# A change to a kernel

A Trainium2 kernel in raw Bass. Each change is traced through the code before it is run; then its result is given, and at the end why.

## The inputs

From the reference program:

~~~python
D_MODEL = 1024
BATCH = 1
SEQ = 256
DEPTH = 1
HEAD_DIM = 64
N_HEADS_MOBA = 8
N_HEADS_SB = 8
W_MOBA = N_HEADS_MOBA * HEAD_DIM
W_SB = N_HEADS_SB * HEAD_DIM
MOBA_BLOCK = 256
MOBA_TOPK = 3
Q_CHUNK = 128
PEER_HEADS = 8
PEER_NKEYS = 128
PEER_N_EXPERTS = PEER_NKEYS * PEER_NKEYS
PEER_QDIM = 256
PEER_HALF = PEER_QDIM // 2
PEER_TOPK = 16
PEER_TOK_CHUNK = 128
RMS_EPS = 1e-6
IN_SPLITS = [W_MOBA, W_MOBA, W_MOBA, W_SB, W_SB, W_SB, D_MODEL, D_MODEL]
IN_WIDTH = sum(IN_SPLITS)
DEPTH_2 = 2
GRID_W = 64
CTX_LEN = 256
N_MIXERS = 3
FFN_HIDDEN = -(-8 * D_MODEL // (3 * 256)) * 256
CONV_WIDTH = 3
MLA_HEADS = D_MODEL // 64
MLA_Q_LORA = 3 * D_MODEL // 4
MLA_KV_LORA = D_MODEL // 4
MLA_NOPE = 64
MLA_ROPE = 32
MLA_V = 64
DIFF_HEADS = 8
DIFF_HEAD_DIM = D_MODEL // (2 * DIFF_HEADS)
ROPE_THETA = 10000.0
NORM_EPS = 1e-6
Q_BLOCK = 128
_drawn_inputs = setup_inputs
def setup_inputs(seed=0):
    out = dict(first_inputs(seed))
    for name, value in second_inputs(seed + 1).items():
        if name != "x":
            out[name + "_2"] = value
    return out
def setup_inputs(seed=0):
    import zlib
    import numpy as np
    out = dict(_drawn_inputs(seed))
    spreads = {}
    factors = {'norm1_g': 3.566,
     'norm2_g': 2.682,
     'final_norm_g': 4.859,
     'ctx_2': 4.269,
     'norm_mix_g_2': 4.061,
     'norm_ffn_g_2': 19.633,
     'conv_b_2': 32.649,
     'mla_q_norm_g_2': 31.418,
     'mla_kv_norm_g_2': 42.054,
     'mla_qn_nope_g_2': 41.968,
     'mla_qn_rope_g_2': 64.0,
     'mla_kn_nope_g_2': 51.268,
     'mla_kn_rope_g_2': 52.587}
    for name, (base, spread) in spreads.items():
        noise = np.random.default_rng([zlib.crc32(name.encode()), seed]).standard_normal(out[name].shape)
        drawn = base * np.exp(spread * noise) if base else spread * noise
        out[name] = jnp.asarray(drawn.astype(out[name].dtype))
    for name, factor in factors.items():
        out[name] = (out[name] * factor).astype(out[name].dtype)
    return out
~~~

## The kernel

This version passes the check below. Parts that the changes do not touch are left out, as marked.

~~~python
from contextlib import ExitStack
import numpy as np
import concourse.bass as bass
from concourse import mybir
P = 128
T = 256
D = 1024
KD = D // P
HID = 2816
KH = HID // P
HEADS = 8
DH = 64
# ... lines 13 to 19 left out
BANKS = 4
# ... lines 21 to 49 left out
EARLY = [("qkv", 0)]
for _s in range(1, FIRST):
    EARLY += [("qkv", _s)] + mod_turns(_s - 1)
for _s in range(HALVES + 3):
    EARLY += mod_turns(beat_mods(_s)[0])
    if _s in BEAT:
        EARLY.append(chunk_name(BEAT[_s]))
    EARLY += mod_turns(beat_mods(_s)[1])
    if _s >= 4 and _s % 2 == 0:
        EARLY.append(("pair", (_s - 4) // 2))
    if 2 <= _s < HALVES + 2:
        EARLY.append(("turn", _s - 2))
# ... lines 62 to 98 left out
PEER += [("peer_scores", _g) for _g in range(3, 8)]
MIXES = [("turn_ctx", _g) for _g in range(4)] + [("mix", 0), ("mixnorm_ctx", 0), ("mix", 1), ("mix", 2), ("mix", 3)]
CONV_OUTS = [("conv_out_lat", 0), ("mixnorm1_ctx", 0)] + [("conv_out_lat", _s) for _s in range(1, 4)]
# ... lines 102 to 108 stand in the diff
          + layer0("ctx", [("conv_in_ctx", 12, 12)])
          + layer0("lat", [("mixnorm_lat", 0, 1), ("conv_in_lat", 12, 12)])
          + [("mixnorm1_lat", 0, 1), ("mla_in", 5, 6),
             ("heads", 11, 0), ("kvq", 0, len(KVQ)),
             ("mla_attention", 0, len(MATT)), ("mla_out", 4, 4), ("ffnnorm1", 0, 1), ("up_1", 22, 22),
             ("down_1", 11, 4), ("turn_out", 0, 4)])
CHUNK = firsts([(n, c) for n, c, _ in STAGES])
GROUP = firsts([(n, g) for n, _, g in STAGES])
PLACE = {x: GROUP["early"] + n for n, x in enumerate(EARLY)} | {x: GROUP["outs"] + n for n, x in enumerate(OUTS)} | {x: GROUP["peer"] + n for n, x in enumerate(PEER)}
# ... lines 118 to 122 left out
RUNS = [("qkv", 20), ("mix", 4), ("peer_q", 8), ("conv_in_lat", 12), ("up_lat", 33), ("up_1", 33)]
NORM_RUNS = ["qkv", "peer_q", "conv_in_lat", "up_lat", "up_1"]
RUN_OF = {"qkv": ("qkv", 0), "gates": ("qkv", 12), "mix": ("mix", 0), "peer_q": ("peer_q", 0), "conv_in_lat": ("conv_in_lat", 0), "up_lat": ("up_lat", 0), "down_lat": ("up_lat", 22),
          "up_1": ("up_1", 0), "down_1": ("up_1", 22)}
# ... lines 127 to 132 left out
SLOTS_P = 256
GROUPS_P = SLOTS_P // TOPK
# ... lines 135 to 142 left out
CTX_AT = ([("conv_in", _s, 4 * _s) for _s in range(12)] + [("convolve", _g, 44 + 2 * _g) for _g in range(4)]
          + [("conv_out", _s, 62 + 4 * _s) for _s in range(4)]
          + [("norm", 0, 90)] + [("up", _s, 98 + 4 * _s) for _s in range(8)]
# ... lines 146 to 152 stand in the diff
        return 4 * (s // 4), D
    if kind == "conv_out":
        return 0, D
    cols = UP_COLS[s // 8]
    return 8 * (s // 8) + s // 4 % 2 * (cols // WIDE), cols
# ... lines 158 to 164 stand in the diff
SEEN = [slice(0, P), slice(P, P + T)]
PACK = P + T
VROWS = firsts([("norm1", 8), ("norm2", 8), ("final", 8), ("mix", 16), ("ffn", 16), ("conv_k", 24),
                ("conv_b", 8), ("q_lat", 6), ("kv_lat", 2), ("c", 8), ("c_ctx", 8), ("qn", 1), ("qr", 1), ("kn", 1), ("kr", 1),
                ("end", 0)])
CCOLS = firsts([("ident", 128), ("ones", 256), ("mean", 128), ("mean_rope", 128), ("turn", 128), ("cos", T), ("sin", T),
                ("iota", 16), ("row", 4), ("eps", 1), ("eps2", 1), ("end", 0),
                ("dist", P + T), ("strict", P + T), ("all", 0)])
def constants():
    c = np.zeros((P, CCOLS["all"]), np.float32)
    def put(name, a):
        c[:a.shape[0], CCOLS[name]:CCOLS[name] + a.shape[1]] = a
    put("ident", np.eye(P))
    put("ones", np.ones((P, 256)))
    put("mean", np.kron(np.eye(2), np.full((NOPE, NOPE), 1.0 / NOPE)))
    put("mean_rope", np.kron(np.eye(4), np.full((ROPE, ROPE), 1.0 / ROPE)))
    axis, half = ROPE // 2, ROPE // 4
# ... lines 182 to 194 left out
    for tile in range(2):
# ... lines 196 to 198 left out
        c[:, CCOLS["dist"] + put_at:CCOLS["dist"] + put_at + s.size] = np.where(s <= q, q - s, BIG)
        c[:, CCOLS["strict"] + put_at:CCOLS["strict"] + put_at + s.size] = np.where(s < q, 0.0, -BIG)
    c[:, CCOLS["iota"]:CCOLS["iota"] + 16] = np.arange(16)
    r = np.arange(P)[:, None]
    put("row", np.concatenate([(r % 64 == 32 * half + np.arange(2)[None, :]) for half in range(2)], axis=1).astype(np.float32))
    c[:, CCOLS["eps"]] = EPS
    c[:, CCOLS["eps2"]] = EPS * EPS
    return c
def program(nc, w, consts_dram, out_dram):
    with ExitStack() as ctx:
        def sb(name, shape, dt=F32):
            return ctx.enter_context(nc.sbuf_tensor(name, shape, dt))
        def sem(name):
            return ctx.enter_context(nc.semaphore(name))
        bank = [ctx.enter_context(nc.psum_tensor(f"bank{b}", [P, 512], F32)) for b in range(BANKS)]
# ... lines 214 to 219 left out
        consts = sb("consts", [P, CCOLS["end"]])
# ... lines 221 to 225 left out
        h_lat = sb("h_lat", [P, KD, T])
# ... lines 227 to 268 left out
        x_tok = view(more, 9472, 2, D)
        ctx_tok = view(big, 0, 2, D)
        masks = view(more, 13824, 2 * PACK)
        vrows = view(more, 13568, P)
# ... lines 273 to 293 left out
        vbuf = [view(more, D * j, D) for j in (6, 7, 0, 1, 8, 9, 10, 11)]
# ... lines 295 to 301 left out
        w_hi = [over(f"high_weights{b}", [P, SLOT], more_at + 4 * SLOT * ((b - CHUNK["conv_in_lat"]) % SLOTS))
# ... lines 303 to 328 left out
        out_tok = view(big, 0, 2, D)
        ident = consts[:, CCOLS["ident"]:CCOLS["ident"] + P]
        ones = consts[:, CCOLS["ones"]:CCOLS["ones"] + 256]
        mean = consts[:, CCOLS["mean"]:CCOLS["mean"] + P]
        mean_rope = consts[:, CCOLS["mean_rope"]:CCOLS["mean_rope"] + P]
        turn = consts[:, CCOLS["turn"]:CCOLS["turn"] + P]
        cos = consts[:, CCOLS["cos"]:CCOLS["cos"] + T]
        sin = consts[:, CCOLS["sin"]:CCOLS["sin"] + T]
        dist = masks[:, 0:PACK]
        strict = masks[:, PACK:2 * PACK]
        iota = consts[:, CCOLS["iota"]:CCOLS["iota"] + 16]
        eps = consts[:, CCOLS["eps"]:CCOLS["eps"] + 1]
        eps2 = consts[:, CCOLS["eps2"]:CCOLS["eps2"] + 1]
        sum_halves = consts[:, CCOLS["row"]:CCOLS["row"] + 4]
# ... lines 343 to 349 stand in the diff
        s_keys = sem("keys_landed")
        w_landed = [sem(f"weights_landed{s}") for s in range(SLOTS)]
        w_free = [sem(f"weights_free{s}") for s in range(SLOTS)]
        full = [sem(f"bank_full{b}") for b in range(BANKS)]
# ... lines 354 to 420 left out
        s_out = sem("out_stored")
# ... lines 422 to 433 left out
        def bank_of(stage, s):
            return group(stage, s) % BANKS
# ... lines 436 to 441 left out
        def wait_full(eng, stage, s, i=0):
            g = group(stage, s)
            eng.wait_ge(full[g % BANKS], i + (g // BANKS + 1))
        def wait_free(eng, stage, s, i=0):
            g = group(stage, s)
            eng.wait_ge(free[g % BANKS], i + (g // BANKS + 1))
# ... lines 448 to 453 left out
        def wait_emptied(eng, stage, s, i=0):
            g = group(stage, s)
            eng.wait_ge(free[g % BANKS], i + (g // BANKS + 2))
# ... lines 457 to 465 left out
        def wait_all_emptied(eng, stage, n):
            for s in range(max(0, n - BANKS), n):
                wait_emptied(eng, stage, s)
# ... lines 469 to 478 left out
        def _(sp):
            def load(stage, s, i, src, shape):
                wait_slot(sp, stage, s, i)
                b = slot_of(stage, s)
                n = shape[0] * shape[1]
                sp.dma_start(ring[b][:, 0:n].rearrange("p (k n) -> p k n", k=shape[0]), src)\
                    .then_inc(w_landed[b], 16)
            def load_wide(stage, m, n, kt=KD, cols=WIDE, first=0):
                mv = m.rearrange("(k p) n -> p k n", p=P)
                for j, s, i in steps(sp, 0, n):
                    load(stage, s, i, mv[:, :, bass.ds(j * cols + first, cols)], (kt, cols))
            def load_deep(stage, m, n):
                mv = m.rearrange("(k p) n -> p k n", p=P)
                load(stage, 0, 0, mv[:, 0:2, :], (2, D))
                for j, s, i in steps(sp, 1, n - 2):
                    load(stage, s, i, mv[:, bass.ds(j * 2, 2), :], (2, D))
                load(stage, n - 1, 0, mv[:, 2 * n - 2:2 * n, :], (2, D))
# ... lines 496 to 499 left out
            def load_context():
                for j in range(3):
                    load_columns("conv_in_ctx", 4 * j, w["conv_w_in_2"][0], D * j, D)
                load_columns("conv_out_ctx", 0, w["conv_w_out_2"][0], 0, D)
                for j in range(3):
                    load_columns("up_ctx", 8 * j, w["ffn_w_gate_2"][0], D * j, UP_COLS[j])
                    load_columns("up_ctx", 8 * j + 4, w["ffn_w_up_2"][0], D * j, UP_COLS[j])
                load_deep("down_ctx", w["ffn_w_down_2"][0], 11)
            def load_ffn(up, down, layer):
                gv = w["ffn_w_gate_2"][layer].rearrange("(k p) n -> p k n", p=P)
                uv = w["ffn_w_up_2"][layer].rearrange("(k p) n -> p k n", p=P)
                for j, s, i in steps(sp, 0, 11, 2):
# ... lines 512 to 514 left out
            def load_layer0(s, first):
# ... lines 516 to 518 left out
                sp.wait_ge(v_landed[(SLOTS_P - 1) % VBUFS], 16 * ((SLOTS_P - 1) // VBUFS + 1))
                for j, c, i in steps(sp, 2, 10):
                    load(first, c, i, mv[:, :, bass.ds(j * WIDE, WIDE)], (KD, WIDE))
                load_wide(f"conv_out_{s}", w["conv_w_out_2"][0], 4)
# ... lines 523 to 530 stand in the diff
            for s in range(SLOTS, 12):
                if s == 6:
                    sp.dma_start(masks, consts_dram[:, CCOLS["end"]:CCOLS["all"]]).then_inc(s_masks, 16)
                load("qkv", s, 0, wi[:, :, s * WIDE:(s + 1) * WIDE], (KD, WIDE))
            load_wide("gates", w["w_in"][0], 8, first=12 * WIDE)
            for stage, key in (("out_moba", "w_out_moba"), ("out_sb", "w_out_sb")):
                mv = w[key][0].rearrange("(k p) n -> p k n", p=P)
                for s in range(2):
                    load(stage, s, 0, mv[:, :, s * 512:(s + 1) * 512], (4, 512))
            wait_emptied(sp, "pair", HALVES // 2 - 1)
            sp.dma_start(ctx_tok, w["ctx_2"][0].rearrange("(a p) d -> p a d", p=P)).then_inc(s_context, 16)
            load_wide("mix", w["w_mix_out"][0], 4)
            sp.dma_start(keys, w["peer_sub_keys"][0].rearrange("h b n c -> n (h b) c")).then_inc(s_keys, 16)
            load_wide("peer_q", w["peer_w_q"][0], 8)
            load_context()
            load_layer0("lat", "conv_in_lat")
# ... lines 547 to 556 left out
            for s in range(8):
                load("heads", 2 + s, 0, mv[:, :, 2 * QH * s:2 * QH * (s + 1)], (6, 2 * QH))
            s, pairs = KV_CHUNKS[2]
# ... lines 560 to 569 stand in the diff
                if j == 1:
                    pool.wait_ge(s_sq_free, 1)
                if j >= 3:
# ... lines 573 to 575 left out
                at = D * (quad % (MOD_QUADS // 2))
                nc.gpsimd.dma_start(mod_w[j % 3], mv[:, 2 * part:2 * part + 2, at:at + D]).then_inc(m_landed[j % 3], 16)
# ... lines 578 to 598 left out
            for n in range(SLOTS_P):
                fetch_v(n)
                if n + UBUFS < SLOTS_P:
# ... lines 602 to 609 left out
            for half in range(2):
                rows = slice(64 - 64 * half, 128 - 64 * half)
                nc.gpsimd.tensor_copy(kcat[rows, half::2, :], kpe[rows, :].unsqueeze(1).to_broadcast([64, MH // 2, 2 * T]))\
# ... lines 613 to 615 left out
        def _(pe):
            def product(stage, rhs, kt, i, s, cols=WIDE, width=T, group=None):
# ... lines 618 to 628 left out
                mm.then_inc(full[bank_of(stage, g)], 1)
# ... lines 630 to 635 left out
            def turns(stage, g, pieces):
                wait_free(pe, stage, g)
                b = bank[bank_of(stage, g)]
                for col, src in pieces:
                    n, m = src.shape[0], src.shape[1]
                    mm = nc.tensor.transpose(b[0:m, col:col + n], src, ident[0:n, 0:n])
                mm.then_inc(full[bank_of(stage, g)], 1)
            def norm(stage):
# ... lines 644 to 648 left out
                mm.then_inc(full[bank_of(stage, 0)], 1)
            def norm_stream(stage):
                wait_free(pe, stage, 0)
                b = bank[bank_of(stage, 0)]
                for g in range(4):
                    pe.wait_ge(s_bank_sq, 4 * STREAMS.index(stage) + g + 1)
                    for k in (2 * g, 2 * g + 1):
                        mm = nc.tensor.matmul(b[:, 0:T], ones[:, 0:P], sq[:, k, :], start=(k == 0), stop=(k == KD - 1))
                mm.then_inc(full[bank_of(stage, 0)], 1)
            def three(out, hi, lo, b, cut, start, stop, high=None, **more_args):
                high = w_hi[b] if high is None else high
# ... lines 660 to 663 left out
            def product_split(stage, i, s, n=None):
# ... lines 665 to 678 left out
                mm.then_inc(full[bank_of(stage, s)], 1)
            def first_pair(stage, n):
# ... lines 681 to 686 left out
                for k in range(KD):
                    pe.wait_ge(s_x_lo, KD * n + k + 1)
                    for c in range(2):
# ... lines 690 to 697 left out
                        if k == KD - 1:
                            mm.then_inc(full[bank_of(stage, c)], 1)
            def down_chunk_split(stage, j, s, i, first, last, banks=range(4)):
                _, _, slot, count = split_of(stage, s)
                pe.wait_ge(w_split[slot], i + count)
                for k in range(2):
                    for m in range(2 * banks[0], 2 * banks[-1] + 2):
# ... lines 705 to 712 left out
                        if last and k == 1 and m % 2 == 1:
                            mm.then_inc(full[b], 1)
# ... lines 715 to 732 left out
            def down_chunk(stage, j, s, i, first, last):
                wait_weights(pe, stage, s, i)
                wt = ring[slot_of(stage, s)].rearrange("p (k n) -> p k n", k=2)
                for k in range(2):
                    for m in range(KD):
                        b = bank_of(stage, m // 2)
                        mm = nc.tensor.matmul(
                            bank[b][:, (m % 2) * T:(m % 2) * T + T], wt[:, k, m * P:(m + 1) * P],
# ... lines 741 to 745 left out
                        if last and k == 1 and m % 2 == 1:
                            mm.then_inc(full[b], 1)
# ... lines 748 to 759 left out
            def mod_turn(quad):
# ... lines 761 to 763 left out
                for m in range(4):
                    mm = nc.tensor.matmul(bank[b][:, 0:16].rearrange("p (h m s) -> p m h s", h=2, m=4)[:, m],
                                          mrow[:, quad % 2, m * P:(m + 1) * P], sum_halves, start=True, stop=True)
                mm.then_inc(full[b], 1)
            def lat(k):
                return nlat[:, k, :]
            def con(k):
                return ncon[:, k, :]
            def turn_tokens(stage, src):
# ... lines 773 to 784 stand in the diff
                    return
                _, _, slot, count = split_of("qkv", s)
                pe.wait_ge(w_split[slot], count)
                wait_free(pe, "qkv", s)
                high, low = (a[slot].rearrange("p (k n) -> p k n", k=KD) for a in (w_hi, w_lo))
                for t in range(2):
                    out = bank[bank_of("qkv", s)][:, t * WIDE:(t + 1) * WIDE]
                    here = slice(t * P, (t + 1) * P)
                    for k in range(KD):
                        mm = nc.tensor.matmul(out, x_hi[:, k, here], high[:, k, :], start=(k == 0), stop=False)
                        if t == k == 0:
                            opens("qkv", s, mm)
                        nc.tensor.matmul(out, x_lo[:, k, here], high[:, k, :], start=False, stop=False)
                        mm = nc.tensor.matmul(out, x_hi[:, k, here], low[:, k, :], start=False, stop=(k == KD - 1))
                mm.then_inc(full[bank_of("qkv", s)], 1)
# ... lines 800 to 809 left out
            wait_emptied(pe, "qkv", 3)
            for s in range(HALVES + 3):
                if s < HALVES:
                    b, kind, h = s % 3, s // HEADS, s % HEADS
                    if s == HEADS:
                        wait_emptied(pe, "qkv", 9)
# ... lines 816 to 824 left out
                if s in BEAT:
                    stage, c = chunk_name(BEAT[s])
                    if stage == "qkv":
# ... lines 828 to 832 left out
                if s >= 4 and s % 2 == 0:
                    g = (s - 4) // 2
                    kind = 2 * g // HEADS
                    if 2 * g % HEADS == 0:
                        wait_emptied(pe, "qkv", 5 + 6 * kind)
# ... lines 838 to 845 left out
                    mm.then_inc(full[bank_of("pair", g)], 1)
# ... lines 847 to 855 left out
            for n, stage in enumerate(("out_moba", "out_sb")):
                for s in range(2):
                    wt = ring[slot_of(stage, s)].rearrange("p (k n) -> p k n", k=4)
                    wait_weights(pe, stage, s)
                    for g in range(2 * s, 2 * s + 2):
# ... lines 861 to 869 left out
                        mm.then_inc(full[bank_of(stage, g)], 1)
# ... lines 871 to 890 left out
            def peer_scores(g):
# ... lines 892 to 899 left out
                mm.then_inc(full[bank_of("peer_scores", g)], 1)
# ... lines 901 to 908 left out
            def deep_chunk(kind, s, rhs):
# ... lines 910 to 913 left out
                for k in range(2):
                    for m in range(cols // P):
# ... lines 916 to 924 left out
                        if s % 4 == 3 and k == 1 and m % 2 == 1:
                            mm.then_inc(full[b], 1)
# ... lines 927 to 988 left out
            mm.then_inc(full[bank_of("mixnorm_lat", 0)], 1)
# ... lines 990 to 1005 left out
            def latent_kv(m, half):
# ... lines 1007 to 1016 left out
                if half == 1:
                    mm.then_inc(full[bank_of("mla_in", m)], 1)
            def latent_kpe(half):
# ... lines 1020 to 1028 left out
                if half == 1:
                    mm.then_inc(full[bank_of("mla_in", 2)], 1)
# ... lines 1031 to 1058 left out
            def kv_pair(n):
# ... lines 1060 to 1072 left out
                mm.then_inc(full[bank_of("kv", 2 * n)], 1)
# ... lines 1074 to 1081 left out
                mm.then_inc(full[bank_of("kv", 2 * n + 1)], 1)
# ... lines 1083 to 1101 left out
            for i in range(QUADS):
# ... lines 1103 to 1114 left out
                mm.then_inc(full[bank_of("q", 2 * i + 1)], 1)
# ... lines 1116 to 1125 left out
                mm.then_inc(full[bank_of("q", 2 * i)], 1)
# ... lines 1127 to 1137 left out
            for s in range(MH + MLAG + 1):
# ... lines 1139 to 1150 left out
                if s >= MLAG + 2 and s % 2 == 0:
                    pair = (s - MLAG - 2) // 2
                    g = MATT.index(("pair", pair))
                    b = bank[bank_of("mla_attention", g)]
# ... lines 1155 to 1162 left out
                    mm.then_inc(full[bank_of("mla_attention", g)], 1)
                if 0 <= s - MLAG < MH:
                    n = s - MLAG
                    pe.wait_ge(s_prob_v, HEADS + n + 1)
                    for half in range(2):
                        turns("mla_attention", MATT.index(("turn", 2 * n + half)),
                              [(256 * a + 128 * t, mprob[n % 3][:, t, (2 * half + a) * P:(2 * half + a + 1) * P])
                               for a in range(2) for t in range(2)])
            wait_all_emptied(pe, "mla_attention", len(MATT))
# ... lines 1172 to 1180 stand in the diff
                act.sem_inc(free[b], 1)
            def start(dst, src):
                nc.scalar.dma_start(dst, src).then_inc(s_vectors, 16)
            for name, key, rows in (("norm1", "norm1_g", 8), ("norm2", "norm2_g", 8), ("mix", "norm_mix_g_2", 16),
# ... lines 1185 to 1188 left out
                start(vrows[a:a + rows, :], w[key].rearrange("l (k p) -> (l k) p", p=P))
            for name, key in (("final", "final_norm_g"), ("c_ctx", "c_ctx_2")):
                start(vrows[VROWS[name]:VROWS[name] + 8, :], w[key].rearrange("(k p) -> k p", p=P))
            start(vrows[VROWS["conv_k"]:VROWS["conv_k"] + 24, :],
                  w["conv_k_2"][0].rearrange("j (k p) -> (j k) p", p=P))
            start(brows[0:96, :], w["mod_b_2"].rearrange("l (k p) -> (l k) p", p=P))
# ... lines 1195 to 1202 stand in the diff
                src = bank[b][rows, cols]
                if len(dst.shape) == 3:
                    src = src.rearrange("p (a n) -> p a n", a=dst.shape[1])
                more_args = {} if bias is None else {"bias": bias}
                nc.scalar.activation(dst, src, func, scale=scale, **more_args).then_inc(free[b], 1)
            def leaves(stage, n, dst, per=2, **kw):
                for j, s, i in steps(act, 0, n):
                    where = bass.ds(j * per, per) if not isinstance(j, int) else slice(j * per, j * per + per)
                    leave(stage, s, dst[:, where, :], i, **kw)
            def squares(stage, g, ready):
                ready(act, g)
                here = slice(2 * g, 2 * g + 2)
                nc.scalar.activation(sq[:, here, :], h_lat[:, here, :], ACT.Square).then_inc(s_bank_sq, 1)
            def prepare_root():
                nc.scalar.activation(small_root[:, :], eps, ACT.Sqrt)
            def root(stage, d, width=T, rows=slice(0, P), slot=0):
                leave(stage, 0, std[rows, slot, 0:width], cols=slice(0, width), rows=rows,
                      func=ACT.Sqrt, scale=1.0 / d, bias=eps[rows, :])
            def high(stage, s, i=0):
                run, n, b, _ = split_of(stage, s)
                wait_weights(act, run, n, i)
                nc.scalar.activation(high_of(stage, s)[:, :], ring[b][:, :], ACT.Copy).then_inc(w_high[b], 1)
# ... lines 1225 to 1232 left out
            def gated(up, dn, n):
                for j, s, i in steps(act, 0, 11, 2):
                    high(up, 2 * s + 3, i)
                    high(up, 2 * s + 4, i)
                    act.wait_ge(s_hid, j + (11 * n + 1))
                    leave(up, 2 * s, hid_raw[:, s % 2], i, func=ACT.Silu)
# ... lines 1239 to 1248 stand in the diff
            wait_emptied(act, "vectors", 0)
            act.wait_ge(s_cvec, 1)
            for s, name in enumerate(("c", "c_ctx")):
# ... lines 1252 to 1261 left out
            def leave_modulation(quad):
                layer, m = quad // (MOD_QUADS // 2), 8 * (quad % (MOD_QUADS // 2))
                leave("mod_turn", quad, mod[:, layer, m:m + 8, :], cols=slice(0, 16))
            def leave_chunk(c):
                stage, s = chunk_name(c)
                kind, n = s // 6, s % 6
                if stage == "gates":
                    leave("gates", s, gate[:, 2 * s:2 * s + 2, :])
                elif n < 4:
                    leave("qkv", s, qk[:, 8 * kind + 2 * n:8 * kind + 2 * n + 2, :], scale=DH ** -0.5 if n < 2 else 1.0)
                else:
                    at = 512 * kind + 256 * (n - 4)
                    leave("qkv", s, vtok[:, :, at:at + 256])
            for s in range(FIRST):
                high("qkv", s + 3)
# ... lines 1277 to 1279 left out
            for s in range(HALVES + 3):
# ... lines 1281 to 1302 left out
                if s >= 4 and s % 2 == 0:
                    leave("pair", (s - 4) // 2, o_t[:, (s - 4) // 2, :], cols=slice(0, T))
                if 2 <= s < HALVES + 2:
                    leave("turn", s - 2, prob_t[(s - 2) % 2], cols=slice(0, PACK))
                if s in BEAT and BEAT[s] + 3 < 20:
                    high("qkv", BEAT[s] + 3)
# ... lines 1309 to 1312 left out
            for n in range(4):
                for j in LAST_MODS[n]:
                    mod_rows(j)
                if n < 3:
                    high("mix", n)
# ... lines 1318 to 1323 left out
            high("mix", 3)
            root("mixnorm_ctx", D)
            for g in range(4):
                squares("norm2", g, lambda eng, g: wait_emptied(eng, "mix", g))
                if g < 3:
                    high("peer_q", g)
            root("norm2", D)
            for g in range(4):
                leave("turn_keys", g, keys_t[:, 4 * g:4 * g + 4, :])
            high_input(1, None)
            def leave_x2():
                for g in range(2):
                    leave("turn_x2", g, x2_tok[:, 1, 512 * g:512 * g + 512])
            def scores(g):
                leave("peer_scores", g, score[:, g // 4, 4 * (g % 4):4 * (g % 4) + 4, :])
            for s in range(8):
                if s + 3 < 8:
                    high("peer_q", s + 3)
                leave("peer_q", s, pq[:, 2 * s:2 * s + 2, :])
                if s == 1:
# ... lines 1344 to 1351 stand in the diff
                    .then_inc(s_pexp, 1)
            def ctx_part(kind, s):
                if kind == "conv_in" and s % 4 == 3:
                    for g in range(s - 3, s + 1):
                        leave("conv_in_ctx", g, cproj[:, 2 * g:2 * g + 2, :])
                if kind == "norm":
                    root("ffnnorm_ctx", D)
                if kind == "up" and s % 8 == 3:
                    first, cols = deep_out("up", s)
# ... lines 1361 to 1366 stand in the diff
                lo = 4 * (quad % 4)
                nc.scalar.activation(gelus[:, lo:lo + 4], dots[:, lo:lo + 4], ACT.Gelu).then_inc(s_gelu, 1)
                if quad == P // 4 - 1:
                    nc.scalar.activation(wide[0][:, :], x2_tok[:, 1, :], ACT.Copy).then_inc(s_xtile, 1)
                act.wait_ge(s_wts, quad + 1)
                for n in range(4 * quad, 4 * quad + 4):
# ... lines 1373 to 1376 left out
                    nc.scalar.activation(diags[n % DIAGS], ident, ACT.Copy, scale=wts[:, n % 16:n % 16 + 1])\
# ... lines 1378 to 1380 left out
                if quad == SQUARE_FIRST // 4:
                    act.wait_ge(s_gfin, 1)
                    nc.scalar.activation(sq[:, :, 0:P], h_lat[:, :, 0:P], ACT.Square).then_inc(s_tile_sq, 1)
                if quad == SLOTS_P // 4 - 1:
# ... lines 1385 to 1390 left out
                for n in range(4 * quad - 4, 4 * quad if quad < SLOTS_P // 4 - 1 else SLOTS_P):
                    for kind, s in ctx_at(n):
                        ctx_part(kind, s)
                for s, n in enumerate(HIGH_AT):
                    if n == 4 * quad + 3:
                        act.wait_ge(s_group, GROUPS_P)
                        high("conv_in_lat", s)
            for c in range(2):
                act.wait_ge(s_padd, 1 + c)
                nc.scalar.activation(sq[:, 4 * c:4 * c + 4, P:2 * P], h_lat[:, 4 * c:4 * c + 4, P:2 * P], ACT.Square)\
# ... lines 1401 to 1403 left out
            nc.scalar.activation(std[:, 0, 0:T], bank[b][:, 0:T], ACT.Sqrt, scale=1.0 / D, bias=eps2)\
                .then_inc(s_final_root, 1)
            nc.scalar.activation(std[:, 1, 0:T], bank[b][:, T:2 * T], ACT.Sqrt, scale=1.0 / D, bias=eps)\
                .then_inc(free[b], 1)
            high_input(2, lambda k: mod[:, 0, k, 0:1])
            high("conv_in_lat", 2)
            for j, s, i in steps(act, 0, 8):
                high("conv_in_lat", s + 3, i)
                leave("conv_in_lat", s, some(cproj, j * 2, 2), i)
            high("conv_in_lat", 11)
            for s in range(8, 12):
                leave("conv_in_lat", s, cproj[:, 2 * s:2 * s + 2, :])
# ... lines 1416 to 1448 left out
            for s in range(3):
                square("mla_in", 3 + s, qlat_sq[:, 2 * s:2 * s + 2, :], QLAT ** -0.5, s_lat_sq)
                leave("mla_in", 3 + s, qlat[:, 2 * s:2 * s + 2, :])
# ... lines 1452 to 1454 left out
            def kv_pair(n):
# ... lines 1456 to 1460 left out
                leave("kv", 2 * n + 1, dst)
# ... lines 1462 to 1473 left out
            for s in range(MH + MLAG + 1):
# ... lines 1475 to 1481 left out
                if s >= MLAG + 2 and s % 2 == 0:
                    pair = (s - MLAG - 2) // 2
                    leave("mla_attention", MATT.index(("pair", pair)), o_mla[:, pair, :], cols=slice(0, T))
                if 0 <= s - MLAG < MH:
                    n = s - MLAG
                    for half in range(2):
                        leave("mla_attention", MATT.index(("turn", 2 * n + half)),
                              mprob_t[:, n % 2, 2 * half:2 * half + 2, :])
            prepare_root()
            for g in range(4):
                squares("ffnnorm1", g, lambda eng, g: wait_emptied(eng, "mla_out", g))
                if g < 3:
                    high("up_1", g)
            root("ffnnorm1", D)
# ... lines 1496 to 1502 stand in the diff
                v.sem_inc(sc_free[b], 1)
            for b in range(2):
                v.sem_inc(side_free[b], 1)
# ... lines 1506 to 1514 left out
            def spread_last(a, n):
                return a.unsqueeze(len(a.shape)).to_broadcast([*a.shape, n])
# ... lines 1517 to 1529 left out
            def low(stage, s, i=0):
                _, _, b, count = split_of(stage, s)
                v.wait_ge(w_high[b], i + count)
                tt(w_lo[b][:, :], ring[b][:, :], high_of(stage, s)[:, :].bitcast(F32), ALU.subtract)\
                    .then_inc(w_split[b], 1)
            def norm_split(n, stage, gain, shift=None, src=None):
# ... lines 1536 to 1541 left out
                for k in range(KD + 1):
                    if k < KD:
                        nc.vector.scalar_tensor_tensor(lat(k), h_lat[:, k, :], gain(k), rstd[:, 0, 0:T],
# ... lines 1545 to 1562 left out
            def hidden_split(up, dn, n):
                for j, s, i in steps(v, 0, 11, 2):
# ... lines 1565 to 1570 left out
                    tt(raw, raw, bank[b][:, :].rearrange("p (a t) -> p a t", a=2), ALU.mult).then_inc(free[b], 1)
# ... lines 1572 to 1597 left out
            def hidden_pair(k, gate_bank, up_bank):
# ... lines 1599 to 1602 left out
                tt(here, here, bank[b][:, :].rearrange("p (a t) -> p a t", a=2), ALU.mult).then_inc(free[b], 1)
# ... lines 1604 to 1625 left out
            for g in range(4):
                wait_emptied(v, "turn_x", g)
                here = slice(2 * g, 2 * g + 2)
                tt(sq[:, here, :], h_lat[:, here, :], h_lat[:, here, :], ALU.mult).then_inc(s_bank_sq, 1)
            low("qkv", 0)
            wait_emptied(v, "vectors", 0)
# ... lines 1632 to 1644 left out
            def front(n):
                b = c = n % 3
                v.wait_ge(sc_full[b], n // 3 + 1)
                scores = sbank[b][:, 0:PACK]
# ... lines 1649 to 1656 left out
                else:
                    if n - 3 >= HEADS:
                        v.wait_ge(s_prob_s, n - 3 - HEADS + 1)
                    tt(logit[:, c], scores, strict, ALU.add).then_inc(sc_free[b], 1)
# ... lines 1661 to 1691 left out
            for n, stage in enumerate(("out_moba", "out_sb")):
                v.wait_ge(s_gated, n + 1)
                for g in range(4):
# ... lines 1695 to 1697 left out
                    tt(here, here, bank[b][:, :].rearrange("p (a t) -> p a t", a=2), ALU.mult).then_inc(free[b], 1)
# ... lines 1699 to 1716 left out
            for g in range(4):
# ... lines 1718 to 1720 left out
                tt(here, here, bank[b][:, :].rearrange("p (a t) -> p a t", a=2), ALU.add).then_inc(free[b], 1)
# ... lines 1722 to 1729 left out
            def choose(g, at):
# ... lines 1731 to 1760 left out
                if at == 3:
# ... lines 1762 to 1765 left out
                    tt(shifted[:, g], best, best[:, 0:1].to_broadcast([P, TOPK]), ALU.subtract).then_inc(s_shift, 1)
# ... lines 1767 to 1794 left out
            def add_first_tile():
                for g in range(2):
# ... lines 1797 to 1799 left out
                    tt(here, here, bank[b][:, :].rearrange("p (k n) -> p k n", k=4), ALU.add).then_inc(free[b], 1)
# ... lines 1801 to 1830 left out
            for at in range(4):
                choose(0, at)
                if at < 3:
                    low("peer_q", 5 + at)
# ... lines 1835 to 1838 left out
            for n in range(SLOTS_P):
# ... lines 1840 to 1864 left out
                for s, at in enumerate(LOW_AT):
                    if n == at:
                        low("conv_in_lat", s)
            weigh(SLOTS_P // 4 - 1)
            for n in range(SLOTS_P - LATER, SLOTS_P):
                if by_vector(n) and n >= SLOTS_P - ADD_LATER:
# ... lines 1871 to 1876 stand in the diff
            norm_split(2, "mixnorm_lat", lambda k: gfin[:, 0, k:k + 1], lambda k: mod[:, 0, k, 0:1], std[:, 0, 0:T])
            wait_emptied(v, "mixnorm_lat", 0)
            settle(nc.vector.reciprocal(rstd[:, 1, 0:T], std[:, 1, 0:T]))
            for k in range(KD):
                last = nc.vector.scalar_tensor_tensor(h_lat[:, k, :], h_lat[:, k, :], vcol("final", k), rstd[:, 1, 0:T],
# ... lines 1882 to 1884 left out
            for j, s, i in steps(v, 0, 8):
                low("conv_in_lat", s + 3, i)
            low("conv_in_lat", 11)
            for s in range(8, 12):
                convolve_pair("lat", s)
            for g in range(4):
                residual_bank("conv_out_lat", 0, 0, h_lat, 0, g)
                if g == 0:
                    norm_ctx("mixnorm1_ctx", 1, 0)
                elif g < 3:
                    low("up_lat", g - 1)
# ... lines 1896 to 1898 left out
            residual("down_lat", 0, 1, h_lat, 0)
            wait_emptied(v, "mixnorm1_lat", 0)
            settle(nc.vector.reciprocal(rstd[:, 0, 0:T], std[:, 0, 0:T]))
            for k in range(KD):
                nc.vector.scalar_tensor_tensor(lat(k), h_lat[:, k, :], gmod[:, 1, 0, k, 0:1], rstd[:, 0, 0:T],
# ... lines 1904 to 1913 left out
            root = inverse_root("kv_ones")
            for k in range(2):
                b = bank_of("mla_in", k)
                scaled(kvlat[:, k, :], bank[b][:, :], vcol("kv_lat", k), root).then_inc(free[b], 1)
                wait_emptied(v, "mla_in", k)
                v.sem_inc(s_kvlat, 1)
            root = inverse_root("kpe_mean")
            b = bank_of("mla_in", 2)
            scaled(kpe, bank[b][:, :], vcol("kr", 0), root).then_inc(free[b], 1)
# ... lines 1923 to 1931 left out
            root = inverse_root("q_ones", T)
# ... lines 1933 to 1935 left out
            def kv_pair(n):
                root = inverse_root(("key_mean", n))
# ... lines 1938 to 1945 left out
            for i in range(QUADS):
                root = inverse_root(("nope_mean", i))
# ... lines 1948 to 1952 left out
                root = inverse_root(("rope_mean", i), T)
                b = bank_of("q", 2 * i + 1)
                here = roped[:, i % 2, :]
                scaled(here, bank[b][:, 0:T], vcol("qr", 0), root).then_inc(free[b], 1)
# ... lines 1957 to 1994 left out
def kernel(**inputs):
# ... lines 1996 to 2004 left out
    consts = nc.dram_tensor("in_consts_dram", arrays["in_consts_dram"].shape, F32, kind="ExternalInput").ap()
# ... lines 2006 to 2009 left out
~~~

## The check

Each version is built for the chip and then run in the instruction-level simulator with its race detector on. The run must end, and the outputs must be finite and agree with the reference within bounds. A version can fail by a data race, a semaphore race, a deadlock, NaN or inf, wrong values, a read of memory that it has not written, or a refusal by the build. The simulator fills memory that was never written with NaN and refuses most reads of bytes that still belong to an earlier tile.

## Change 1, to the kernel above

~~~diff
--- before.py
+++ after.py
@@ -102,7 +102,7 @@
 NORMS = ["norm1", "mixnorm_ctx", "norm2", "ffnnorm_ctx", "mixnorm_lat", "mixnorm1_ctx", "ffnnorm_lat", "ffnnorm1"]
 SUMS = ["mixnorm_ctx", "ffnnorm_ctx", "mixnorm1_ctx"]
 STREAMS = ["norm1", "norm2", "ffnnorm_lat", "mixnorm1_lat", "ffnnorm1"]
-STAGES = ([("turn_x", 0, 4), ("vectors", 0, 2), ("norm1", 0, 1), ("early", 0, len(EARLY)), ("qkv", 12, 0),
+STAGES = ([("turn_x", 0, 4), ("norm1", 0, 1), ("vectors", 0, 2), ("early", 0, len(EARLY)), ("qkv", 12, 0),
            ("gates", 8, 0), ("outs", 0, len(OUTS)), ("out_moba", 2, 0), ("out_sb", 2, 0), ("mixes", 0, len(MIXES)), ("mix", 4, 0),
            ("norm2", 0, 1), ("turn_keys", 0, 4),
            ("peer", 0, len(PEER)), ("peer_q", 8, 0)]
@@ -146,7 +146,7 @@
           + [("up", _s, 133 + 4 * (_s - 8)) for _s in range(8, 24)]
           + [("down", _s, 200 + 4 * _s) for _s in range(11)])
 HIGH_AT = [243, 247]
-LOW_AT = [248, 252]
+LOW_AT = [248]
 UP_COLS = [D, D, HID - 2 * D]
 def deep_out(kind, s):
     if kind == "conv_in":
@@ -158,7 +158,7 @@
 LATER = 10
 TURN_AT = 131
 SQUARE_FIRST = 160
-FIRST_SUMS = SLOTS_P - 3
+FIRST_SUMS = SLOTS_P - 9
 def ctx_at(n):
     return [(kind, s) for kind, s, at in CTX_AT if at == n]
 SCORED = [6, 5, 5, 0]
@@ -343,7 +343,9 @@
         shifted = gates_p[:, :].rearrange("p (g k) -> p g k", g=GROUPS_P)
         def vcol(name, k):
             return vec[:, VROWS[name] + k:VROWS[name] + k + 1]
-        s_tokens = sem("constants_and_tokens_landed")
+        s_ident = sem("identity_landed")
+        s_tokens = [sem(f"tokens_landed{t}") for t in range(2)]
+        s_consts = sem("constants_landed")
         s_vectors = sem("vectors_landed")
         s_context = sem("context_landed")
         s_masks = sem("masks_landed")
@@ -523,8 +525,10 @@
                 load_ffn(f"up_{s}", f"down_{s}", 0)
             for b in range(SLOTS):
                 sp.sem_inc(w_free[b], 1)
-            sp.dma_start(x_tok, w["x"][0].rearrange("(a p) d -> p a d", p=P)).then_inc(s_tokens, 16)
-            sp.dma_start(consts[:, :], consts_dram[:, 0:CCOLS["end"]]).then_inc(s_tokens, 16)
+            sp.dma_start(ident, consts_dram[:, 0:P]).then_inc(s_ident, 16)
+            for t in range(2):
+                sp.dma_start(x_tok[:, t, :], w["x"][0][t * P:t * P + P, :]).then_inc(s_tokens[t], 16)
+            sp.dma_start(consts[:, P:CCOLS["end"]], consts_dram[:, P:CCOLS["end"]]).then_inc(s_consts, 16)
             wi = w["w_in"][0].rearrange("(k p) n -> p k n", p=P)
             for s in range(SLOTS):
                 load("qkv", s, 0, wi[:, :, s * WIDE:(s + 1) * WIDE], (KD, WIDE))
@@ -560,10 +564,13 @@
             load("heads", s, 0, kvv[:, :, 256 * pairs[0]:256 * pairs[-1] + 256], (2, 256 * len(pairs)))
             load_wide("mla_out", w["mla_w_out_2"][0], 4)
             load_ffn("up_1", "down_1", 1)
-            wait_all_emptied(sp, "turn_out", 4)
-            sp.dma_start(out_dram[0].rearrange("(a p) d -> p a d", p=P), out_tok).then_inc(s_out, 16)
-            sp.wait_ge(s_out, 16)
-        N_VECTORS = 16 * 24
+            for g in range(4):
+                half, t = g // 2, g % 2
+                wait_emptied(sp, "turn_out", g)
+                sp.dma_start(out_dram[0][t * P:t * P + P, 512 * half:512 * half + 512],
+                             out_tok[:, t, 512 * half:512 * half + 512]).then_inc(s_out, 16)
+            sp.wait_ge(s_out, 64)
+        N_VECTORS = 16 * 16
         @block.gpsimd
         def _(pool):
             for j in range(2 * MODS):
@@ -773,12 +780,23 @@
                 for g in range(4):
                     turns(stage, g, [(256 * a + 128 * t, src[:, t, (2 * g + a) * P:(2 * g + a + 1) * P])
                                      for a in range(2) for t in range(2)])
-            pe.wait_ge(s_tokens, 32)
-            turn_tokens("turn_x", x_tok)
+            pe.wait_ge(s_ident, 16)
+            for t in range(2):
+                pe.wait_ge(s_tokens[t], 16)
+                for g in range(4):
+                    if t == 0:
+                        wait_free(pe, "turn_x", g)
+                    b = bank_of("turn_x", g)
+                    for a in range(2):
+                        mm = nc.tensor.transpose(bank[b][:, 256 * a + 128 * t:256 * a + 128 * t + 128],
+                                                 x_tok[:, t, (2 * g + a) * P:(2 * g + a + 1) * P], ident)
+                    if t == 1:
+                        mm.then_inc(full[b], 1)
+            pe.wait_ge(s_consts, 16)
+            norm_stream("norm1")
             pe.wait_ge(s_vectors, N_VECTORS)
             turns("vectors", 0, [(0, vrows[0:VROWS["end"], :])])
             turns("vectors", 1, [(0, brows[0:96, :])])
-            norm_stream("norm1")
             def qkv_chunk(s):
                 if s % 6 < 4:
                     product_split("qkv", 0, s, 0 if s == 0 else None)
@@ -1172,9 +1190,11 @@
             products("mla_out", lambda k: o_mla[:, k, :], 4)
             norm_stream("ffnnorm1")
             ffn_split("up_1", "down_1", 1)
-            wait_all_emptied(pe, "down_1", 4)
             for g in range(4):
-                turns("turn_out", g, [(P * a, h_lat[:, 4 * (g % 2) + a, (g // 2) * P:(g // 2) * P + P]) for a in range(4)])
+                half, t = g // 2, g % 2
+                for b in range(2 * half, 2 * half + 2):
+                    wait_emptied(pe, "down_1", b)
+                turns("turn_out", g, [(P * a, h_lat[:, 4 * half + a, t * P:t * P + P]) for a in range(4)])
         @block.scalar
         def _(act):
             for b in range(BANKS):
@@ -1195,8 +1215,7 @@
             for name, key, copies in (("qn", "mla_qn_nope_g_2", 2), ("qr", "mla_qn_rope_g_2", 4),
                                       ("kn", "mla_kn_nope_g_2", 2), ("kr", "mla_kn_rope_g_2", 4)):
                 r, n = VROWS[name], P // copies
-                for c in range(copies):
-                    start(vrows[r:r + 1, n * c:n * c + n], w[key])
+                start(vrows[r:r + 1, :].rearrange("p (c n) -> p c n", c=copies), w[key].unsqueeze(1).to_broadcast([1, copies, n]))
             def leave(stage, g, dst, i=0, cols=slice(0, 512), rows=slice(0, P), func=ACT.Copy, scale=1.0, bias=None):
                 wait_full(act, stage, g, i)
                 b = bank_of(stage, g)
@@ -1239,10 +1258,11 @@
                 for j, s, i in steps(act, 3, 8):
                     high(dn, s, i)
             leaves("turn_x", 4, h_lat)
+            high("qkv", 0)
+            act.wait_ge(s_consts, 16)
+            root("norm1", D)
             leave("vectors", 0, vec[:, :], cols=slice(0, VROWS["end"]))
             leave("vectors", 1, modb[:, :], cols=slice(0, 96))
-            high("qkv", 0)
-            root("norm1", D)
             high_input(0, None)
             for s in range(1, 3):
                 high("qkv", s)
@@ -1344,8 +1364,6 @@
                     leave_x2()
                 if s >= 3 and s % 2 == 1:
                     scores(s // 2 - 1)
-            for g in range(3, 8):
-                scores(g)
             def peer_exp(g):
                 act.wait_ge(s_shift, g + 1)
                 nc.scalar.activation(shifted[:, g], shifted[:, g], ACT.Exp, accum_out=sums[:, 0, g:g + 1])\
@@ -1361,6 +1379,8 @@
                     for g in range(cols // WIDE):
                         leave("up_ctx", first + g, hid[:, s - 3 + 2 * g:s - 1 + 2 * g, :], func=ACT.Silu)
             peer_exp(0)
+            for g in range(3, 8):
+                scores(g)
             peer_exp(1)
             for quad in range(SLOTS_P // 4):
                 act.wait_ge(s_dot, 4 * quad + 4)
@@ -1496,7 +1516,7 @@
             high_input(4, lambda k: mod[:, 1, 24 + k, 0:1])
             gated("up_1", "down_1", 1)
             for g in range(4):
-                leave("turn_out", g, out_tok[:, g // 2, 512 * (g % 2):512 * (g % 2) + 512])
+                leave("turn_out", g, out_tok[:, g % 2, 512 * (g // 2):512 * (g // 2) + 512])
         @block.vector
         def _(v):
             for b in range(4):
@@ -1871,6 +1891,7 @@
                     add_row(n)
                 for kind, s in ctx_at(n):
                     ctx_part(kind, s)
+            low("conv_in_lat", 1)
             add_last_tile()
             v.wait_ge(s_padd, 2)
             v.wait_ge(s_final_root, 1)
~~~

### Trace

1. The hunks in order.
   - `STAGES`: norm1 becomes group 4 and vectors become groups 5 and 6.
   - `LOW_AT` drops 252, and `FIRST_SUMS` goes from 253 to 247.
   - `s_tokens` is split into `s_ident`, two `s_tokens[t]` and `s_consts`. The SP loads are split to match.
   - The output store becomes four DMAs on `s_out`, and `N_VECTORS` becomes 256.
   - PE turn_x is ordered by token tile, and `norm_stream("norm1")` moves before the vectors turns.
   - turn_out is renumbered on PE and ACT with per-half waits.
   - The q/k gain rows use one broadcast DMA each.
   - ACT order changes: high qkv 0 and root norm1 come before the vectors leaves, and `peer_exp(0)` comes before scores 3..7.
   - Vector runs `low("conv_in_lat", 1)` after the slot loop.

2. Stage numbers. turn_x holds groups 0..3. norm1 as group 4 sits in bank 0, vectors in banks 1 and 2, and early still starts at 7 in bank 3. PE's wait for norm1 is `free[0] >= 2`: the initial increment plus the leave of turn_x 0. `wait_emptied(v, "vectors", 0)` is `free[1] >= 3`: initial, turn_x 1, vectors 0. Vectors 1 needs `free[2] >= 2`. Every later group keeps its bank and count, so the swap is self-consistent.

3. Token loads. `ident` is columns 0..127 since `CCOLS["ident"]` is 0, and the second constants DMA writes from column 128 on, so they are disjoint. Each load has its own semaphore and each wait is for the full 16. PE waits `s_ident`, then each tile. For t=0 it waits free for g=0..3 and writes columns 0..127 and 256..383. For t=1 it writes 128..255 and 384..511, then increments `full[b]` once. All 512 columns are written before ACT's leave, and MATMULs complete in order. Transposes accumulate nothing, so clearing the bank's bits again at each is harmless: the PSUM page of the Trainium skill says `first_mm` clears bits, not data.

4. Who reads the other constants first? PE reads `ones` in norm1 after `s_consts >= 16`. ACT reads `eps` in `root("norm1", D)` after its own wait. Vector first does squares and low, which use none, and then waits vectors 0 emptied, an increment of ACT after its wait. Later users of `iota` and `ident` come through those chains. Closed.

5. Does the start cycle? PE norm1 needs `s_bank_sq` 1..4 from vector, which needs only the turn_x leaves. ACT high qkv 0 needs only landed weights. Root norm1 needs PE norm1. PE vectors needs 256 and free banks. Vector low qkv 0 needs high qkv 0. ACT leaves vectors before `high_input(0)`, whose vector work needs `vec`. The chain runs forward with no cycle.

6. Can anything now overwrite `vrows` or `brows` before PE reads them? High and low qkv 0 used to follow the vectors leaves and now precede them. `vrows` occupies `more` 13568..13695; masks start at 13824. The high slots sit at `more` offsets of 2048 words from the start of that region. The low slots, `brows` and `mod_w` addresses are in left-out lines. x_tok ends at 11520, and no printed region meets `vrows`. GpSimd's second modulation load waits `s_sq_free`, whose increment is also left out. No overlap is shown by printed lines, though this remains the least visible place.

7. `N_VECTORS`. The old gain loop issued 2+4+2+4 = 12 DMAs; now it issues 4, so 24 - 12 + 4 = 16 and the total is 256. The destination is `[1, copies, n]` over 128 words of one row; the source of shape `[1, n]` becomes `[1, 1, n]` broadcast to `[1, copies, n]`. A repeated source is allowed by the DMA page of the Trainium skill, and each destination element is named once. Values equal the old copies.

8. turn_out by hand. g=0: half 0, t 0, k tiles 0..3 to `out_tok[:, 0, 0:512]`. g=1: half 0, t 1. g=2: half 1, t 0, k tiles 4..7 to columns 512..1023. g=3: half 1, t 1. PE, ACT and SP all use g//2 as the half and g%2 as the tile. PE waits down_1 banks 0,1 for half 0 and 2,3 for half 1. Down group b holds m = 2b and 2b+1, so half 0 is tiles 0..3. ffnnorm1 squares already rely on per-bank emptying of mla_out for h_lat. Does the turn_out 0 write to `out_tok` meet pending readers of `big`? PE has finished down_1 in program order, and the residual of banks 2,3 works on PSUM and h_lat; its body is left out. The four stores total 64, waited once at 64.

9. peer_exp(0) earlier. It needs `s_shift >= 1` from `choose(0, 3)`. Before that vector runs `low("peer_q", 5..7)`, whose highs ACT issues at s=2..4. `choose(0, ·)` needs tile 0's first heads, from scores(0) left at s=3; scores 1 and 2 leave at s=5 and 7. Since low peer_q 7 precedes `choose(0, 3)` and PE makes scores 3 only after peer_q, early chooses could not have needed scores 3. PE may stall on banks meanwhile, but vector does not await it. The final choose's own waits are left out; head 0 has no need of scores 3..7.

10. low conv_in_lat 1. High 1 occurs at n=247, quad 61. Low 1 now comes after the loop, still before `norm_split(2, ...)` and the lows of 3 onward. PE waits `w_split` for it only in conv_in_lat. Order per slot and counts are the same.

11. `FIRST_SUMS` = 247. Tile 0 squares are made at quad 40, and `s_tile_sq` comes then. The bank must be free of ctx groups: the last down_ctx chunk is at n=240, with its emptying on vector near there. PE at 247 needs weights of quad 61, so vector is already past 240, though that alone does not show the emptying done. No wait on PE's later slots is seen; the sum code itself is left out.

12. Weighed: the changes keep counts, banks and values consistent. The riskiest access is the earlier norm1 and high/low against `vrows`/`brows`, closed by the `vrows` offset and the PE vectors wait as far as printed. Next is peer_exp(0), closed by the low/choose order. The forecast is a pass.

Verdict before the run: it passes the check (chance of passing: 82 in 100).

### Result

The version passed the check. It also gave the right result on a Trainium2 chip.

## Why change 1 passed

A near version failed with a semaphore race:

~~~text
SemaphoreRace: PE (I-2824) waits for semaphore $100 identity_and_tokens_landed >= 32, which can be met by SP (I-70) (incremented it to 16), SP (I-71) (incremented it to 32) and also by SP (I-71) (incremented it to 32), SP (I-72) (incremented it to 48): on hardware the wait may pass after either.
~~~

From that version to this one:

~~~diff
--- before.py
+++ after.py
@@ -344,5 +344,6 @@
         def vcol(name, k):
             return vec[:, VROWS[name] + k:VROWS[name] + k + 1]
-        s_tokens = sem("identity_and_tokens_landed")
+        s_ident = sem("identity_landed")
+        s_tokens = [sem(f"tokens_landed{t}") for t in range(2)]
         s_consts = sem("constants_landed")
         s_vectors = sem("vectors_landed")
@@ -525,7 +526,7 @@
             for b in range(SLOTS):
                 sp.sem_inc(w_free[b], 1)
-            sp.dma_start(ident, consts_dram[:, 0:P]).then_inc(s_tokens, 16)
+            sp.dma_start(ident, consts_dram[:, 0:P]).then_inc(s_ident, 16)
             for t in range(2):
-                sp.dma_start(x_tok[:, t, :], w["x"][0][t * P:t * P + P, :]).then_inc(s_tokens, 16)
+                sp.dma_start(x_tok[:, t, :], w["x"][0][t * P:t * P + P, :]).then_inc(s_tokens[t], 16)
             sp.dma_start(consts[:, P:CCOLS["end"]], consts_dram[:, P:CCOLS["end"]]).then_inc(s_consts, 16)
             wi = w["w_in"][0].rearrange("(k p) n -> p k n", p=P)
@@ -780,6 +781,7 @@
                     turns(stage, g, [(256 * a + 128 * t, src[:, t, (2 * g + a) * P:(2 * g + a + 1) * P])
                                      for a in range(2) for t in range(2)])
+            pe.wait_ge(s_ident, 16)
             for t in range(2):
-                pe.wait_ge(s_tokens, 16 * (t + 2))
+                pe.wait_ge(s_tokens[t], 16)
                 for g in range(4):
                     if t == 0:
~~~

The easiest place to break is the split token load. Three SP DMAs feed PE in sequence: `ident`, `x_tok[:, 0, :]` and `x_tok[:, 1, :]`.

In the near version all three added 16 to one `s_tokens`. PE waited `16 * (t + 2)`, so 32 before the first tile. The message says that 32 can be met by I-70 with I-71, or by I-71 with I-72. The second pair leaves out one of the three loads. From the order of the `dma_start` lines these are likely `ident` and the two tiles, so the transposes could start with `ident` or a tile not fully landed. The later wait for 48 was the full total and had no such choice.

The deciding rule is in the message. The Trainium skill's DMA page supports it: a DMA's engines finish independently, completion is not in issue order, and while several transfers in flight share a semaphore, a count below their total does not prove that a given one has landed.

Here `s_ident` and `s_tokens[t]` each receive one DMA and are waited at 16. `s_consts` is alike. The shared `s_out` and `s_vectors` stay sound because their only printed waits are for the totals: 4 x 16 = 64, and 16 x 16 = 256.

The trace in hindsight. The forecast was right. Step 3 decided it: "Each load has its own semaphore and each wait is for the full 16" is the fact whose absence made the near version race, though step 12 ranked `vrows` and `peer_exp(0)` as riskier. Step 6 took the high-slot spacing and the unseen addresses of the low slots, `brows` and `mod_w` on trust. Step 9's claim that `choose(0, 3)` needs no scores 3, step 8's residual body and step 11's bank order in the sums also rested on left-out lines. The pass found no fault in these places in the simulator, and the chip run gave the right result. It does not supply the missing reasons.

To carry over. When one DMA is split so that a consumer can start on the first part, check that every wait below the total counts a semaphore fed by that part alone, or one whose other increments are each ordered after the wait or after the increments it counts; with all the DMAs in flight together, a shared semaphore is sound only where the wait is for the sum of all its DMAs.
